# A change to a kernel

A Trainium2 kernel in Tile. Each change is traced through the code before it is run; then its result is given, and at the end why.

## The inputs

From the reference program:

~~~python
D_MODEL = 1024
BATCH = 1
SEQ = 1024
DEPTH = 1
DEC_BATCH = 1
DEC_SEQ = 1024
PAST_LEN = 128
D_MIX = D_MODEL
MLA_HEADS = 4
NOPE_DIM = 128
ROPE_DIM = 64
V_DIM = 128
QK_DIM = NOPE_DIM + ROPE_DIM
Q_LORA = 256
KV_LORA = 128
ROPE_THETA = 10000.0
Q_BLOCK = 128
MLA_WIDTH = MLA_HEADS * V_DIM
FOURIER_WIDTH = D_MIX - MLA_WIDTH
F_GROUPS = 8
F_GROUP_DIM = FOURIER_WIDTH // F_GROUPS
D_IN = Q_LORA + KV_LORA + ROPE_DIM + FOURIER_WIDTH
D_FF = int(math.ceil(8 * D_MODEL / 3 / 256) * 256)
N_MOD = 6
EPS = 1e-6
kernel_name = "hybrid_mla_fnet_adaln_encoder"
_drawn_inputs = setup_inputs
def setup_inputs(seed: int = 0) -> dict:
    key = jax.random.key(seed)
    ks = jax.random.split(key, 24)
    f32 = jnp.float32
    def nrm(k, shape, fan_in, mult=1.0):
        return jax.random.normal(k, shape, f32) * (mult * fan_in ** -0.5)
    def gain(k, shape):
        return 1.0 + 0.05 * jax.random.normal(k, shape, f32)
    return {
        "x_prompt": jax.random.normal(ks[0], (BATCH, SEQ, D_MODEL), f32),
        "x_sample": jax.random.normal(ks[1], (DEC_BATCH, DEC_SEQ, D_MODEL), f32),
        "c_prompt": jax.random.normal(ks[2], (BATCH, D_MODEL), f32),
        "c_sample": jax.random.normal(ks[3], (DEC_BATCH, D_MODEL), f32),
        "w_ada": nrm(ks[4], (DEPTH, D_MODEL, N_MOD * D_MODEL), D_MODEL, 0.5),
        "b_ada": 0.02 * jax.random.normal(ks[5], (DEPTH, N_MOD * D_MODEL), f32),
        "g_mix": gain(ks[6], (DEPTH, D_MODEL)),
        "w_in": nrm(ks[7], (DEPTH, D_MODEL, D_IN), D_MODEL),
        "g_q_lat": gain(ks[8], (DEPTH, Q_LORA)),
        "w_uq": nrm(ks[9], (DEPTH, Q_LORA, MLA_HEADS * QK_DIM), Q_LORA),
        "g_kv_lat": gain(ks[10], (DEPTH, KV_LORA)),
        "w_ukv": nrm(ks[11], (DEPTH, KV_LORA, MLA_HEADS * (NOPE_DIM + V_DIM)), KV_LORA),
        "w_four": nrm(ks[12], (DEPTH, F_GROUPS, F_GROUP_DIM, F_GROUP_DIM), F_GROUP_DIM),
        "w_out": nrm(ks[13], (DEPTH, D_MIX, D_MODEL), D_MIX),
        "g_ffn": gain(ks[14], (DEPTH, D_MODEL)),
        "w_gate": nrm(ks[15], (DEPTH, D_MODEL, D_FF), D_MODEL),
        "w_up": nrm(ks[16], (DEPTH, D_MODEL, D_FF), D_MODEL),
        "w_down": nrm(ks[17], (DEPTH, D_FF, D_MODEL), D_FF),
        "g_final": gain(ks[18], (D_MODEL,)),
    }
def setup_inputs(seed=0):
    import zlib
    import numpy as np
    out = dict(_drawn_inputs(seed))
    spreads = {}
    factors = {'b_ada': 2.799,
     'g_mix': 6.41,
     'g_q_lat': 8.0,
     'w_uq': 3.144,
     'g_kv_lat': 8.0,
     'g_ffn': 3.898}
    for name, (base, spread) in spreads.items():
        noise = np.random.default_rng([zlib.crc32(name.encode()), seed]).standard_normal(out[name].shape)
        drawn = base * np.exp(spread * noise) if base else spread * noise
        out[name] = __import__('jax').numpy.asarray(drawn.astype(out[name].dtype))
    for name, factor in factors.items():
        out[name] = (out[name] * factor).astype(out[name].dtype)
    return out
~~~

## The kernel

This version passes the check below. Parts that the changes do not touch are left out, as marked.

~~~python
import functools
import math
from contextlib import ExitStack
import numpy as np
import concourse.bass as bass
import concourse.tile as tile
from concourse import mybir
from concourse.masks import make_identity
from concourse._compat import with_exitstack
F32 = mybir.dt.float32
F32R = mybir.dt.float32r
BF16 = mybir.dt.bfloat16
# ... lines 13 to 17 left out
P = 128
D = 1024
N = 1024
NC = D // P
# ... lines 22 to 32 left out
FF = 2816
NF = FF // P
# ... lines 35 to 47 left out
def hybrid_encoder_kernel(ctx: ExitStack, tc: tile.TileContext, a: dict):
# ... lines 49 to 52 left out
    def split(hi, lo, src, eng=None):
        here["a"] = nc.scalar.copy(hi, src).ins
        here["v"] = (eng or nc.vector).tensor_tensor(out=lo, in0=src, in1=rd(hi), op=ALU.subtract).ins
    def first(early, late):
# ... lines 57 to 63 left out
    def mm3(out, lh, ll, rh, rl, first, last, cont=False):
        nc.tensor.matmul(out, lh, rh, start=first, stop=False, skip_group_check=cont)
        nc.tensor.matmul(out, lh, rl, start=False, stop=False, skip_group_check=cont)
        here["t"] = nc.tensor.matmul(out, ll, rh, start=False, stop=last, skip_group_check=cont).ins
# ... lines 68 to 101 left out
    wo_d = dram.tile([P, 4, D], F32, name="wo_d")
    wm_d = [dram.tile([P, 4, D], F32, name=f"wm_d{s}") for s in range(2)]
    wn_d = dram.tile([NY2, D], F32, name="wn_d")
# ... lines 105 to 107 left out
    fo_d = [dram.tile([N, D], F32, name=f"fo_d{s}") for s in range(2)]
    x2_d = [dram.tile([N, D], F32, name=f"x2_d{s}") for s in range(2)]
    s_d = [dram.tile([7, NF // 2, P, 512], F32, name=f"s_d{s}") for s in range(2)]
    t_d = dram.tile([4, NF // 2, P, 512], F32, name="t_d")
# ... lines 112 to 140 left out
    with ExitStack() as st:
# ... lines 142 to 144 left out
        pp = st.enter_context(tc.tile_pool(name="p1_ps", bufs=8, space=PSUM, reuse_waits="tile"))
        def bank():
            return pp.tile([P, 512], F32, tag="b", name="bank")
        def xtile():
            return w2.tile([P, D], F32, tag="x", name="xt", bufs=4)
# ... lines 150 to 199 left out
        def fold_q(wukT):
            for h in range(HEADS):
                ps = bank().rearrange("p (a b) -> p a b", a=4)
                for c in range(2):
                    nc.tensor.matmul(ps[:, c, :], wuqT[:, h, c * P : (c + 1) * P], wukT[:, h, :], start=True, stop=True)
                    nc.vector.scalar_tensor_tensor(
                        out=wq[:, c, h * P : (h + 1) * P], in0=ps[:, c, :], scalar=gq[:, c : c + 1], in1=gkvr,
# ... lines 207 to 211 left out
        def fold_out(h, wo2, wuvT, outs):
            for g in range(2):
                gs = slice(512 * g, 512 * g + 512)
                ps = bank()
                nc.tensor.matmul(ps, wuvT[:, h, :], wo2[:, h % 2, gs], start=True, stop=True)
                nc.vector.tensor_scalar(out=outs[g], in0=ps, scalar1=gq[:, 2:3], scalar2=None, op0=ALU.mult)
# ... lines 218 to 231 left out
        def extras():
            cols1 = [(2 * D, D), (5 * D, D)]
# ... lines 234 to 256 left out
            for g in range(2):
# ... lines 258 to 262 left out
                for c in range(4):
                    k, i = c // 2, c % 2
                    ps = bank()
                    for q in range(2):
                        with tc.issue_after(here["t"]):
                            nc.tensor.matmul(ps[64 * q : 64 * q + 64, :], lw[:, 2 * i + q, 64 * k : 64 * k + 64], wo4[i][:, q, gs],
                                             start=True, stop=True)
                    for s in range(2):
                        so = stile("so")
                        nc.vector.tensor_tensor(out=so, in0=ps, in1=ga[s], op=ALU.mult)
# ... lines 273 to 284 left out
        def wz_split(i, t):
            for b in range(0, 4, 2):
                split(wz_h[:, i + b : i + b + 2, :], wz_l[:, i + b : i + b + 2, :], t[:, b : b + 2, :])
        def prep_wcs(i, wf):
            ps = bank().rearrange("p (a b) -> p a b", a=4)
            for p in range(4):
                nc.tensor.matmul(ps[:, p, :], wf[:, p, (i % 2) * P : (i % 2 + 1) * P], c2, start=True, stop=True)
            for v, sl in ((ps[:, :, 0:64], slice(0, NCOS)), (ps[:, :, 64:128], slice(NZC, NCS))):
# ... lines 293 to 296 left out
            v = ps[:, :, 64:128:32].unsqueeze(1).broadcast_to([P, 3, 4, 2])
# ... lines 298 to 314 left out
        def squares(k, ms):
            for u in range(2):
                jk = w.tile([P, D], BF16, tag="junk", name="junk", bufs=1)
# ... lines 318 to 343 left out
        def flip(k, g):
# ... lines 345 to 363 left out
            if k == 0:
                gs = slice(2 * g, 2 * g + 2)
                split(st1["hh", k][:, gs], st1["hl", k][:, gs], hf[:, gs])
        def evenodd(k, root=None):
# ... lines 368 to 371 left out
            for i, op in enumerate((ALU.add, ALU.subtract)):
# ... lines 373 to 383 left out
                for g in range(2):
                    gs = slice(4 * g, 4 * g + 4)
                    split(fh[:, gs], fl[:, gs], f[:, gs])
# ... lines 387 to 424 left out
        def z_square(pz, mz):
            jk = w.tile([P, D], BF16, tag="junk", name="junk", bufs=1)
# ... lines 427 to 429 left out
        def z_out(k, u, pz, sk, rz):
# ... lines 431 to 446 left out
            split(kv[:, 0, :], kv[:, 1, :], sk[:, QL : QL + KVL])
# ... lines 448 to 454 left out
        def latents(k, u):
# ... lines 456 to 468 left out
            split(both[:, 0], both[:, 1], pl)
# ... lines 470 to 515 left out
        wo2 = [wo_load(0, wide("hf", (P, 2, D)))]
# ... lines 517 to 531 left out
        wo2.append(wo_load(1, wide("hl1", (P, 2, D))))
# ... lines 533 to 614 left out
        def pair(k):
# ... lines 616 to 623 left out
            def prepare(kk):
                scale_t(kk)
                st1["steps"] = evenodd(kk)
                next(st1["steps"])
            def between(c):
# ... lines 629 to 634 left out
                else:
                    if k + 1 < nk:
                        next(st1["steps"], None)
                        next(st1["steps"], None)
# ... lines 639 to 642 left out
            if k + 1 < nk:
                with tc.issue_after(here["zc"]):
                    next(st1["steps"], None)
# ... lines 646 to 661 left out
        def raw_tile(name):
            return wr.tile([P, NT], F32, tag="raw", name=name, bufs=8)
        for _ in range(8):
            raw_tile("raw")
# ... lines 666 to 670 left out
        def table_load(k):
            for c in range(2):
                raws[k, c] = raw_tile("raw")
                nc.sync.dma_start(raws[k, c][:, : (NT, 512)[k]], a[("tcos", "tsin")[k]][:, c, :])
        table_load(0)
        cor = raw_tile("raw")
        nc.sync.dma_start(cor[:, :NTE], a["tcor"])
        def zcos_split(s, eng=None):
            z = [wr.tile([P, 4, NCOS], F32R, tag=f"z{i}", name=f"zh{i}", bufs=1) for i in range(2)]
            for c in range(0, 4, 2):
                split(z[0][:, c : c + 2], z[1][:, c : c + 2], zc[s][:, c : c + 2, :NCOS], eng)
            return z
        def nyq_split():
            for s in range(2):
                ss = slice(NNYQ * s, NNYQ * s + NNYQ)
                split(zn[0][:, :, ss], zn[1][:, :, ss], zc[s][:, :, NCOS:])
# ... lines 687 to 690 left out
        def wm_loads(s, g, h):
            raw = [raw_tile("wraw")[:, :512] for _ in range(2)]
            for c in range(2):
                here["wraw"] = nc.sync.dma_start(raw[c], wm_d[s][:, 2 * h + c, 512 * g : 512 * g + 512]).ins
            return raw
        def wm_half(s, g, h, pool, raw=None):
# ... lines 697 to 701 left out
            raw = wm_loads(s, g, h) if raw is None else raw
            for c in range(2):
                if h == 0:
                    split(wm[0][:, c, :], wm[1][:, c, :], raw[c])
                else:
                    nc.scalar.activation(wm[0][:, c, :], raw[c], AF.Copy, scale=cmask[:, 6:7])
                    nc.vector.scalar_tensor_tensor(out=wm[1][:, c, :], in0=raw[c], scalar=cmask[:, 6:7],
# ... lines 709 to 713 left out
        split(zxs[0], zxs[1], zx)
        z0 = zcos_split(0)
        for c in range(2):
            split(tb[0][0][:, c, :], tb[0][1][:, c, :], raws[0, c])
# ... lines 718 to 731 left out
    S = {}
# ... lines 733 to 749 left out
        S[s] = (lat, ckv)
# ... lines 751 to 782 left out
    def absorb_q(s, b, h, bankf):
# ... lines 784 to 789 left out
        split(qa[0], qa[1], pq[:, :256])
        S["qa", s, b, h] = qa
    def stage3_loads():
        for tag, n, bufs in (("qp", 512, 4), ("hv", 512, 2), ("sk", 512, 2), ("gah", 512, 1), ("qa0", 256, 3), ("qa1", 256, 3),
                             ("ckv0", 1024, 1), ("ckv1", 1024, 1), ("ql0", 512, 2), ("ql1", 512, 2), ("rc", 512, 1), ("rs", 512, 1)):
# ... lines 795 to 801 left out
        for i in range(2):
            last = nc.sync.dma_start(rd(ql[i]), lat_d[0][:, i, 0:2, 0:256]).ins
        def then(out, in_):
            nonlocal last
            with tc.issue_after(last):
                last = nc.sync.dma_start(out, in_).ins
        then(rc, a["ropec"])
        then(rs, a["ropes"])
        S["ld"] = last
# ... lines 811 to 816 left out
    with ExitStack() as st:
# ... lines 818 to 820 left out
        pp = st.enter_context(tc.tile_pool(name="p2_ps", bufs=1, space=PSUM, reuse_waits="tile"))
# ... lines 822 to 828 left out
        for tag, n, bufs in (("wm010", 2, 1), ("wm110", 2, 1), ("wn1", 1, 1), ("A0", 2, 1), ("A1", 2, 1), ("B0", 2, 1), ("B1", 2, 1),
                             ("wnh", 1, 1), ("wn0", 1, 1), ("wm001", 2, 1), ("wm101", 2, 1)):
# ... lines 831 to 840 left out
        def zsplit(s, zcos=None):
# ... lines 842 to 844 left out
            with behind() if s == 0 else ExitStack():
                for c in range(0, 4, 2):
                    split(zsin[0][:, c : c + 2], zsin[1][:, c : c + 2], zs[s][:, c : c + 2, :])
            zh[s] = (zcos, zsin)
        def dft(s, mid=None):
            z = zh.pop(s)
            A = [w.tile([P, 2, 512], F32R, tag=f"A{i}", name=f"A{i}", bufs=1) for i in range(2)]
            last = [w.tile([P, 2, 2], F32R, tag=f"An{i}", name=f"An{i}", bufs=1) for i in range(2)]
            B = [w.tile([P, 2, 512], F32R, tag=f"B{i}", name=f"B{i}", bufs=1) for i in range(2)]
# ... lines 854 to 856 left out
            for q in (0, 2, 1) if s == 0 else (0, 1):
# ... lines 858 to 873 left out
                else:
                    parts = [(A[i][:, q, :], last[i][:, q, :]) for i in range(2)]
                split(parts[0][0][:, :256], parts[1][0][:, :256], pe[:m, :256])
                split(parts[0][0][:, 256:], parts[1][0][:, 256:], po[:m, :256])
                split(parts[0][1], parts[1][1], pe[:m, 256:NTE])
# ... lines 879 to 889 left out
            for q in range(2):
# ... lines 891 to 897 left out
                split(B[0][:, q, :], B[1][:, q, :], pb)
            return A, B, nyt, last
# ... lines 900 to 912 left out
        def prep_wm(s, gs, ready=None):
            wms.setdefault(s, {})
            for g in gs:
                wnr, raw = ready or prep_loads(s, g)
                wn = wn1 if ready else prep_wn(s, g, wnr)
                with ExitStack() as st:
# ... lines 919 to 921 left out
                    halves = [wm_half(s, g, h, w, raw[h]) for h in range(2)]
                    wms[s][g] = halves, list(wn)[-1]
        def fourier_out(s, ABn, j, g):
            A, B, ny, last = ABn
            (wc, wd), wn = wms[s][g]
# ... lines 927 to 929 left out
            for q in range(2):
                mm3(pa, A[0][:, q, js], A[1][:, q, js], wc[0][:, q, :], wc[1][:, q, :], q == 0, False)
# ... lines 932 to 939 left out
            if j == 0:
                pn = bank2()
                for q in range(2):
                    mm3(pn[:2, :], last[0][:, q, :], last[1][:, q, :], wc[0][:, q, :], wc[1][:, q, :], q == 0, False)
# ... lines 944 to 949 left out
        with behind():
            for c in range(2):
                split(tb[1][0][:, c, :], tb[1][1][:, c, :], raws[1, c][:, :512])
# ... lines 953 to 962 left out
        def mod2(c):
            if c + 3 < NC:
                mod2_load(c + 3)
            if c == 0:
                chunks["ps"] = bank2("d")
            wt = chunks.pop(c)
            for j in range(4):
                nc.tensor.matmul(chunks["ps"][32 * j : 32 * j + 32, :], scT[:, c, :], wt[:, j, :],
                                 start=(c == 0), stop=(c == NC - 1))
        def mod2_load(c):
            chunks[c] = wa.tile([P, 4, 512], F32, tag="wada2", name="wada2", bufs=4)
            nc.sync.dma_start(chunks[c], a["w_ada"][c * P : (c + 1) * P, 3 * D : 3 * D + 2048].rearrange("p (j n) -> p j n", n=512))
# ... lines 975 to 983 left out
        for s in range(2):
            for t in range(8):
# ... lines 986 to 1011 left out
                if s == 0:
# ... lines 1013 to 1019 left out
                    if t in (4, 6):
                        c = t // 2 - 2
                        with behind():
                            split(wq_h[:, c, :], wq_l[:, c, :], rd(wq_l[:, c, :]))
            if s == 0:
                mr = wa.tile([P, 512], F32, name="modrow2")
                def last_mod():
                    mod2(NC - 2)
                    mod2(NC - 1)
                    here["mr"] = nc.vector.tensor_copy(mr, chunks.pop("ps")).ins
# ... lines 1030 to 1037 left out
    wv = [tl.tile([P, HEADS, D], F32R, tag=f"wv{i}", name=f"wv{i}") for i in range(2)]
# ... lines 1039 to 1042 left out
    def out_load(s, b, u):
        r0 = (2 * b + u) * P
        x2 = tl.tile([P, D], F32, tag="x2", name="x2", bufs=2)
# ... lines 1046 to 1055 left out
    def norm2(s, b, u, pool):
# ... lines 1057 to 1060 left out
        xn = pool.tile([P, D], F32, tag="xn", name="xn", bufs=1)
        sq = nc.scalar.activation(xn, x2, AF.Square, scale=1.0 / 32.0, accum_out=ms[:, 0:1]).ins
        r = rstd(ms[:, 0:1], 1)
        here["n"] = sq, nc.vector.tensor_scalar(out=xn, in0=x2, scalar1=r[:, 0:1], scalar2=None, op0=ALU.mult).ins
        S["xn", s, b, u] = xn
    def flip_h(s, b, u):
        r0 = (2 * b + u) * P
        xn = S.pop(("xn", s, b, u))
        for g in range(2):
            ht = tl.tile([P, 4, P], F32, tag="ht", name="ht", bufs=2)
            pt = tbank("pht")
            for c in range(4):
                nc.tensor.transpose(pt[:, c, :], xn[:, (4 * g + c) * P : (4 * g + c + 1) * P], ident)
# ... lines 1074 to 1088 left out
    with ExitStack() as st:
        w = st.enter_context(tc.tile_pool(name="p3", bufs=1, side="right", reuse_waits="tile"))
        pp = st.enter_context(tc.tile_pool(name="p3_ps", bufs=1, space=PSUM, reuse_waits="tile"))
        st.enter_context(E0)
        st.enter_context(E3)
        def scores(s, b, h, u):
# ... lines 1095 to 1097 left out
            ps = pp.tile([P, N], F32, tag="s", name="ps_s", bufs=2)
            for g in range(2):
                gs = slice(512 * g, 512 * g + 512)
                o = ps[:, gs]
# ... lines 1102 to 1110 left out
            nc.vector.tensor_reduce(out=mx, in_=ps, axis=AX.X, op=ALU.max)
            ins = nc.vector.tensor_scalar(out=nb, in0=mx, scalar1=-SCALE, scalar2=None, op0=ALU.mult).ins
            if "late" in S:
                first(ins, S.pop("late"))
            p = w.tile([P, N], F32, tag="p", name="p", bufs=3)
            nc.scalar.activation(p, ps, AF.Exp, bias=nb, scale=SCALE, accum_out=sm)
# ... lines 1117 to 1120 left out
        def flip_p(s, b, h, u):
# ... lines 1122 to 1129 left out
            for g in range(2):
# ... lines 1131 to 1133 left out
                split(pth[:, 4 * g : 4 * g + 4, u, :], ptl[:, 4 * g : 4 * g + 4, u, :], pt)
        def values(s, b, h):
# ... lines 1136 to 1143 left out
            split(o[0][:, h, :], o[1][:, h, :], po[:, :256])
# ... lines 1145 to 1147 left out
            S["ga"] = e.tile([P, 512], F32, tag="gah", name="gah")
            nc.sync.dma_start(S["ga"], ga_d[32 * g + s, :].partition_broadcast(P))
        def comb_h(s, c):
            A = e.tile([P, 4, 512], F32, tag="lat00", name="hca")
            B = e.tile([P, 4, 512], F32, tag="lat01", name="hcb")
# ... lines 1153 to 1161 left out
        def wv_load(s, g):
            gs = slice(512 * g, 512 * g + 512)
            raw4 = (w if s == 0 else e).tile([P, 4, 512], F32, tag=f"lat{1 - s}{g}", name="wvr4")
            for h in range(HEADS):
                raw = raw4[:, h, :]
                nc.sync.dma_start(raw, wo_d[:, h, gs])
                if s == 1:
                    nc.gpsimd.tensor_tensor(out=raw, in0=raw, in1=S["ga"], op=ALU.mult)
                S["wv", h, g] = raw
# ... lines 1171 to 1174 left out
        def wv_split(i):
            h, g = i % 4, i // 4
            gs = slice(512 * g, 512 * g + 512)
            with behind():
                split(wv[0][:, h, gs], wv[1][:, h, gs], S.pop(("wv", h, g)))
# ... lines 1180 to 1195 left out
            todo[k].append(lambda i=i: add_x(i))
        for u in range(2):
            todo[60 + u].append(lambda u=u: out_load(1, 2, u))
        for k in range(nit + 4):
            if k >= nit:
                i = k - nit
                out_proj(1, 2, i // 2, i % 2)
                S["tail", i] = here["v"]
                if i == 1:
                    norm2(1, 2, 0, tl)
                    S["tail", 5], S["tail", 6] = here["n"]
            if k < nit:
                s, b, h, u = items[k]
                scores(s, b, h, u)
                nxt = items[k + 8 - k % 8] if k + 8 - k % 8 < nit else None
                i = k % 8
                if nxt is not None:
                    if i == 0 and k > 0:
                        load_q(*nxt[:2])
                    if i == 3 and nxt[1] == 0:
                        load_seq(nxt[0], w)
                    if i in (3, 4):
                        rope_q(*nxt[:2], i - 3, gbank)
                    if i in (5, 6):
                        rope_flip(*nxt[:2], i - 5, tbank)
                if u == 1 and k + 1 < nit:
                    absorb_q(*items[k + 1][:3], gbank)
            if 0 <= k - 1 < nit:
                flip_p(*items[k - 1])
                if k == nit:
                    S["tail"] = here["a"], here["v"]
            if 0 <= k - 3 < nit and (k - 3) % 2 == 1:
                values(*items[k - 3][:3])
                if k == nit + 2:
                    S["tail", 4], S["tail", 7] = here["v"], here["a"]
            m = k - 11
            if 0 <= m < 8 * NOUT:
                out_step(*divmod(m // 8, 4), m % 8)
                if m % 8 in (1, 3) and k + 1 < nit:
                    S["late"] = here["n"][1]
            for f in todo.get(k, ()):
                f()
    with ExitStack() as st:
        w = st.enter_context(tc.tile_pool(name="p5", bufs=1, reuse_waits="tile"))
        HK = (0, 5, 1, 6, 4, 3, 2)
        HSRC = {0: (0, 0), 1: (4, 0), 3: (4, 1), 4: 0, 5: 1, 6: 2, 2: 3}
# ... lines 1242 to 1249 stand in the diff
                k = HK[i]
                src = h2_d[s][:, HSRC[k][0] : HSRC[k][0] + 4, 512 * HSRC[k][1] : 512 * HSRC[k][1] + 512] \
                    if isinstance(HSRC[k], tuple) else hc_d[s][:, :, HSRC[k], :]
                if HSTAGE[s][i] is None:
# ... lines 1254 to 1259 stand in the diff
                        nc.sync.dma_start(t[:, c : c + 2, :], src[:, c : c + 2, :])
                    raw[k] = t
            ahead = 4 if s == 0 else 2
            then = {0: 4, 1: 5, 4: 6} if s == 0 else {i: i + 2 for i in range(5)}
# ... lines 1264 to 1272 stand in the diff
            for i, k in enumerate(HK):
                H[k] = [quad(f"H{k}{j}", F32R) for j in range(2)]
                for c in range(0, 4, n):
                    if HSTAGE[s][i] is None:
# ... lines 1277 to 1292 stand in the diff
                S["xn", 1, 3, u] = xn
        def sums_w(b, out, eng):
            b11, b21, b12, b22 = b
            t3, t2, t4 = (out(i) for i in range(3))
            sub(t3, b22, b12, eng)
            sub(b12, b12, b11, eng)
            sub(t2, b22, b12, eng)
            here["s"] = sub(t4, b21, t2, eng)
            return [b11, t2, b21, t3, b12, t4, b22]
        def norm3(u, jk=None):
            x2 = S.pop(("x2", 1, 3, u))
            nc.gpsimd.dma_start(x2_d[1][(6 + u) * P : (7 + u) * P, :], x2)
            ms = tiny.tile([P, 2], F32, name="ms2")
            if jk is None:
                jk = tl.tile([P, D], BF16, tag="ht", name="jk", bufs=2)
            nc.scalar.activation(jk, x2, AF.Square, scale=1.0 / 32.0, accum_out=ms[:, 0:1])
            r = rstd(ms[:, 0:1], 1)
            return lambda: nc.vector.tensor_scalar(out=S["xn", 1, 3, u], in0=x2, scalar1=r[:, 0:1], scalar2=None, op0=ALU.mult)
        def flip2(b, xn, bankf, hts):
            for g in range(4):
                pt = bankf().rearrange("p (c u t) -> p c u t", c=2, u=2)
                for c in range(2):
                    for u in range(2):
                        nc.tensor.transpose(pt[:, c, u, :], xn[u][:, (2 * g + c) * P : (2 * g + c + 1) * P], ident)
                ht = hts(g).rearrange("p (c t) -> p c t", c=2)
                for c in range(2):
                    cc = 2 * g + c
                    nc.scalar.activation(ht[:, c, :], pt[:, c].rearrange("p u t -> p (u t)"), AF.Identity,
                                         bias=sh2[1][:, cc : cc + 1], scale=s2[1][:, cc : cc + 1])
                nc.sync.dma_start(h2_d[1][:, 2 * g : 2 * g + 2, 256 * b : 256 * b + 256], ht)
        H = {}
        xb = tail.enter_context(tc.tile_pool(name="p4x", bufs=1, side="right", reuse_waits="tile"))
        prep = prep_h(H, 0, 2)
        next(prep)
        r, wc = S.pop("rgu"), quad("H41")
        after_a, after_v = S.pop("tail")
        with tc.issue_after(after_a), tc.issue_after(after_v):
            next(prep)
            next(prep)
            first(here["a"], S.pop(("tail", 5)))
            first(here["v"], S.pop(("tail", 6)))
            first(here["v"], S.pop(("tail", 2)))
# ... lines 1335 to 1341 stand in the diff
                next(prep)
        S["jk3"] = wc[:, 3, :]
        r = wc = None
        norm2(1, 2, 1, xb)
        def prep_step(n):
            with tc.issue_after(here["v"]):
                for _ in range(n):
                    next(prep, None)
        for n in range(4):
            out_proj(1, 3, n // 2, n % 2)
            if n == 1:
                norm3(0)()
            prep_step((2, 0, 0, 0)[n])
            if n == 1:
                hts = quad("H40")
                flip2(2, [S.pop(("xn", 1, 2, u)) for u in range(2)], lambda: tbank("pht").rearrange("p a b -> p (a b)"),
                      lambda g: hts[:, g, :])
                hts = None
        tail.close()
        tail.close()
        w5 = st.enter_context(tc.tile_pool(name="p5b", bufs=1, side="right", reuse_waits="tile"))
        pp = st.enter_context(tc.tile_pool(name="p5_ps", bufs=8, space=PSUM, reuse_waits="tile"))
        def bank():
            return pp.tile([P, 512], F32, tag="b", name="bank")
        def val():
            return w5.tile([P, 512], F32, tag="v", name="val", bufs=VALS)
        def hl(v):
            h = w5.tile([P, 512], F32R, tag="wh", name="wh", bufs=8)
            if "gf" not in S:
                S["gf"] = w5.tile([P, D], F32, name="gf")
                w5.tile([P, 2, 512], F32, tag="ga", name="tdb", bufs=1)
            l = w5.tile([P, 512], F32R, tag="wl", name="wl", bufs=8)
            split(h, l, v)
            return h, l
        gf, first_w = None, None
        order = [fi + half * (NF // 2) for fi in range(NF // 2) for half in range(2)]
        pending = []
        for s in range(2):
            def combos(n, first=False):
                f = order[n]
                if first and n == 1:
                    b = [val() for _ in range(4)]
# ... lines 1384 to 1393 stand in the diff
                for t, e, u in ((a11, 0, 0), (a21, 0, 1), (a12, 4, 0), (a22, 4, 1)):
                    nc.sync.dma_start(t, h2_d[s][:, c + e, 512 * u : 512 * u + 512])
                sb = val()
                add(a22, a21, a22, nc.gpsimd)
                sub(sb, a22, a11, nc.gpsimd)
                sub(a21, a11, a21, nc.gpsimd)
                sub(a12, a12, sb, nc.gpsimd)
                for i, t in enumerate((a22, sb, a21, a12)):
                    nc.gpsimd.dma_start(hc_d[s][:, c, i, :], t)
            def down_combos(f):
                wd_ = a["w_down"]
                b1 = w5.tile([P, 2, 512], F32, tag="ga", name="tdb", bufs=1)
                nc.sync.dma_start(b1, wd_[f * P : f * P + P, :].rearrange("p (a b) -> p a b", a=2))
                r2 = slice((f + NF // 2) * P, (f + NF // 2) * P + P)
                b21 = val()
                nc.sync.dma_start(b21, wd_[r2, :512])
                b22 = val()
                nc.sync.dma_start(b22, wd_[r2, 512:])
                t2 = val()
                b11, b12 = b1[:, 0, :], b1[:, 1, :]
                sub(b11, b12, b11, nc.gpsimd)
                nc.gpsimd.dma_start(t_d[1, f], b11)
                sub(t2, b22, b11, nc.gpsimd)
                nc.gpsimd.dma_start(t_d[2, f], t2)
                sub(b12, b22, b12, nc.gpsimd)
                nc.gpsimd.dma_start(t_d[3, f], b12)
                sub(b21, b21, t2, nc.gpsimd)
                nc.gpsimd.dma_start(t_d[0, f], b21)
            def prod(ps, k, wt, first):
                wh, wl = wt
                for c in range(4):
                    cs = slice(c * P, c * P + P)
                    mm3(ps, wh[:, cs], wl[:, cs], H[k][0][:, c, :], H[k][1][:, c, :], first and c == 0, c == 3, not first)
            def store_s(k, fi, v, eng):
                eng.dma_start(s_d[s][k, fi], v)
            def put_s(fi, A):
                a11, a12, a21, a22 = A[0, 0], A[0, 1], A[1, 0], A[1, 1]
                store_s(0, fi, a11, nc.sync)
                store_s(1, fi, a12, nc.sync)
                store_s(3, fi, a22, nc.sync)
                v1 = val()
                add(v1, a21, a22, nc.gpsimd)
                store_s(4, fi, v1, nc.gpsimd)
                sub(a21, a11, a21, nc.gpsimd)
                store_s(6, fi, a21, nc.gpsimd)
                v2 = val()
# ... lines 1440 to 1444 left out
            if s == 0:
                wts = [hl(w0[i]) for i in range(4)]
# ... lines 1447 to 1451 left out
            A = {}
            late = None
            for n, f in enumerate(order):
                cur, nxt = wts, []
                src = combos(n + 1, s == 0 and n == 0) if n + 1 < NF else None
# ... lines 1457 to 1459 left out
                elif s == 0 and n > 0:
# ... lines 1461 to 1463 left out
                def step(j, ps, k, first, src=src):
                    prod(ps, k, cur[j], first)
                    if s == 0 and n == 0:
                        if j == 0:
                            cur.extend(hl(v) for v in w0[4:])
                            w0.clear()
# ... lines 1470 to 1478 left out
                        if j == 3:
                            src = S["w1"] = sums_w(src, lambda i: val(), nc.vector)
                        src = S["w1"]
                        for i in ((), (), (), (0, 1), (2, 3), (4,), (5, 6))[j]:
                            nxt.append(hl(src[i]))
                        if j == 6:
                            flip2(3, [S.pop(("xn", 1, 3, u)) for u in range(2)], bank, lambda g: val())
                    elif s == 1 and n == 0:
                        if j == 2:
                            with tc.issue_after(here["u2"]):
                                S["w1"] = sums_w(src, lambda i: val(), nc.vector)
# ... lines 1490 to 1494 left out
                    elif src is not None:
                        nxt.append(hl(src[j]))
# ... lines 1497 to 1522 left out
                nc.scalar.activation(p1, p1, AF.Silu)
                nc.vector.tensor_tensor(out=u3, in0=p1, in1=u3, op=ALU.mult)
                step(6, z, 2, False)
                add(u2, z, u2, nc.vector)
                nc.vector.tensor_tensor(out=u2, in0=sg, in1=u2, op=ALU.mult)
                A[0, n % 2] = u2
                A[1, n % 2] = u3
                if n % 2 == 1:
                    late = (n // 2, A)
                    A = {}
                wts = nxt
            put_s(*late)
            ga = w5.tile([P, D], F32, tag="ga", name="ga2", bufs=1)
            if gf is None:
                gf = S["gf"]
                nc.sync.dma_start(gf, a["g_final"].partition_broadcast(P))
            for j in range(2):
                nc.sync.dma_start(ga[:, 512 * j : 512 * j + 512], ga_d[64 + 32 * j + s, :].partition_broadcast(P))
            Hn = {} if s == 0 else None
            held = []
            def prep_last():
                tags = ("H00", "H01", "H50", "H51", "H10", "H11", "H60", "H61", "H40", "H41", "H30")
                raw = {}
                def load(f):
                    raw[f] = quad(("H21", "H31")[f % 2])
                    nc.sync.dma_start(raw[f][:, 0, :], s_d[1][2, f])
                    nc.sync.dma_start(raw[f][:, 1, :], bsrc(2, f))
                load(0)
                for f, tag in enumerate(tags):
                    if f + 1 < len(tags):
                        load(f + 1)
                    yield
                    q = quad(tag, F32R)
                    for i in range(2):
                        split(q[:, 2 * i, :], q[:, 2 * i + 1, :], raw[f][:, i, :])
                        if i == 0:
                            yield
                    raw.pop(f)
                    held.append(q)
                    yield
            if s == 1:
                H.clear()
            prep1 = prep_h(Hn, 1, 1) if s == 0 else prep_last()
            def put_next(f):
                next(prep1, None)
            wd = a["w_down"]
            def bsrc(k, f):
# ... lines 1570 to 1580 stand in the diff
                    bh, bl = hl(raw[:, 1, :])
                    for t in range(4):
                        tt = slice(t * P, t * P + P)
                        mm3(ps[t], ah[:, tt], al[:, tt], bh, bl, first and f == 0, last and f == NF // 2 - 1, not first)
                    if hook is not None:
                        hook(f)
            def resid(v, t, g, ps):
                gs = slice(512 * g[1], 512 * g[1] + 512)
                r0 = 512 * g[0] + P * t
                xr = val()
                nc.gpsimd.dma_start(xr, x2_d[s][r0 : r0 + P, gs])
                nc.vector.tensor_tensor(out=v, in0=(v if ps is None else ps), in1=ga[:, gs], op=ALU.mult)
                add(v, v, xr, nc.gpsimd)
            m, me = {}, {}
            def first_squares(half, t, v):
                m[half, t] = tiny.tile([P, 2], F32, name=f"ms_{half}")
                me[half, t] = tiny.tile([P, 1], F32, name=f"me_{half}")
                jk = val()
                nc.scalar.activation(jk, v, AF.Square, scale=1.0 / 32.0, accum_out=m[half, t][:, 0:1])
                nc.gpsimd.tensor_scalar(out=me[half, t], in0=m[half, t][:, 0:1], scalar1=EPS, scalar2=None, op0=ALU.add)
            def last_part(half, t, v, g, ps, z, m=m, me=me, ga=ga):
                nc.vector.tensor_tensor(out=z, in0=ps, in1=ga[:, 512 * g : 512 * g + 512], op=ALU.mult)
                add(v, v, z, nc.vector)
                nc.scalar.activation(z, v, AF.Square, scale=1.0 / 32.0, accum_out=m[half, t][:, 1:2])
                return rstd(m[half, t][:, 1:2], 1, me[half, t])
            def rows_out(v0, v1, half, g, ps, s=s, last_part=last_part):
                rr = {}
                def scale(t):
                    for j, v in enumerate((v0[t], v1[t])):
                        nc.vector.scalar_tensor_tensor(out=v, in0=v, scalar=rr[t][:, 0:1], in1=gf[:, 512 * j : 512 * j + 512],
                                                       op0=ALU.mult, op1=ALU.mult)
                def store(t):
                    r0 = 512 * half + P * t
                    for j, v in enumerate((v0[t], v1[t])):
                        nc.gpsimd.dma_start(ys[s][r0 : r0 + P, 512 * j : 512 * j + 512], v)
                    v0[t] = v1[t] = None
                def at(i):
                    if 0 <= i - 3 < 4:
                        store(i - 3)
                    if 0 <= i - 2 < 4:
                        scale(i - 2)
                    if i < 4:
                        rr[i] = last_part(half, i, (v0, v1)[g][i], g, ps[i], val())
                        ps[i] = None
                return [functools.partial(at, i) for i in range(7)]
            def hooks(todo, also=None):
                def at(f):
                    if also is not None:
                        also(f)
                    if todo:
                        with behind():
                            todo.pop(0)()
                return at
            X = [bank() for _ in range(4)]
            Y = [bank() for _ in range(4)]
            prod2(X, 0, True, True)
            p1 = [val() for _ in range(4)]
            for t in range(4):
                nc.scalar.copy(p1[t], X[t])
            prod2(Y, 5, True, True, put_next)
            u2 = [val() for _ in range(4)]
            for t in range(4):
                add(u2[t], Y[t], p1[t], nc.vector)
            prod2(X, 1, False, True, put_next)
            c11 = [val() for _ in range(4)]
            for t in range(4):
                resid(c11[t], t, (0, 0), X[t])
            prod2(Y, 6, False, True, put_next)
            u3 = [val() for _ in range(4)]
            for t in range(4):
                add(u3[t], Y[t], p1[t], nc.vector)
            Z = [bank() for _ in range(4)]
            def early0(t):
                resid(u2[t], t, (0, 1), None)
                first_squares(0, t, c11[t])
            def early1(t):
                add(u3[t], Z[t], u3[t], nc.vector)
                resid(u3[t], t, (1, 1), None)
            def early2(t):
                first_squares(1, t, u3[t])
                if s == 1:
                    nc.vector.tensor_tensor(out=c11[t], in0=c11[t], in1=gf[:, :512], op=ALU.mult)
            prod2(Z, 4, True, True, hooks([functools.partial(early0, t) for t in range(4)]
                                          + [functools.partial(resid, p1[t], t, (1, 0), None) for t in range(4)],
                                          put_next if s == 1 else None))
            for _ in prep1:
                pass
            prod2(Y, 3, False, True, hooks([functools.partial(early1, t) for t in range(4)]
                                           + [functools.partial(early2, t) for t in range(4)]))
            steps = rows_out(p1, u3, 1, 0, Y)
            if s == 1:
                ext = quad("H20")
                for t in range(4):
                    tt = slice(t * P, t * P + P)
                    for f, q in enumerate(held):
                        mm3(Z[t], q[:, 0, tt], q[:, 1, tt], q[:, 2, :], q[:, 3, :], False, f == NF // 2 - 1, True)
                        if steps and f % 3 == 2:
                            steps.pop(0)()
                    r = last_part(0, t, u2[t], 1, Z[t], ext[:, t, :])
                    nc.vector.tensor_tensor(out=u2[t], in0=u2[t], in1=gf[:, 512:], op=ALU.mult)
                    for g, v in enumerate((c11[t], u2[t])):
                        nc.vector.tensor_scalar(out=v, in0=v, scalar1=r[:, 0:1], scalar2=None, op0=ALU.mult)
                        nc.sync.dma_start(ys[1][P * t : P * t + P, 512 * g : 512 * g + 512], v)
                break
            def first_combos(f):
                if f == NF // 2 - 2:
                    S["w0"] = combos(0)
            prod2(Z, 2, False, True, hooks(steps, first_combos))
            first_w = [hl(v) for v in S.pop("w0")]
            pending = rows_out(c11, u2, 0, 1, Z)
            X = Y = Z = None
            H = Hn
def _slots():
    ev, od = np.arange(0, 256, 2), np.arange(1, 256, 2)
    t = np.concatenate([ev, [256], 512 - ev[1:], od, 512 - od])
    m = (N - t) % N
    m[0] = 512
    return np.concatenate([t, m])
def _constants():
    slots = _slots()
    f4 = np.float32
    inv = f4(1.0) / (f4(10000.0) ** (np.arange(0, ROPE, 2, dtype=f4) / f4(ROPE)))
    ang = (slots.astype(f4)[:, None] * inv[None, :].astype(f4)).astype(f4)
    c, s = np.cos(ang).astype(f4), np.sin(ang).astype(f4)
    ropec = np.concatenate([c, c], 1).reshape(8, P, ROPE).transpose(1, 0, 2)
    ropes = np.concatenate([-s, s], 1).reshape(8, P, ROPE).transpose(1, 0, 2)
    l = np.arange(32)
    cc = np.arange(GD)
    ch = np.cos(2 * np.pi * cc[:, None] * l[None, :] / GD) / 256.0
    ch[:, 0] *= 0.5
    sh = np.sin(2 * np.pi * cc[:, None] * l[None, :] / GD) / 256.0
    sh[:, 0] = np.cos(np.pi * cc) / 256.0
    c2 = np.zeros((P, P))
    for b in range(2):
        c2[64 * b : 64 * b + 64, 32 * b : 32 * b + 32] = ch
        c2[64 * b : 64 * b + 64, 64 + 32 * b : 64 + 32 * b + 32] = sh
    t = np.concatenate([slots[0:P], slots[2 * P : 3 * P]]).astype(np.int64)
    ke = np.concatenate([slots[:256], [512]]).astype(np.int64)
    ko = slots[256:512].astype(np.int64)
    tcos = np.zeros((256, NT))
    tcos[:, :257] = np.cos(2 * np.pi * ((t[:, None] * ke[None, :]) % N) / N)
    tcos[:, NTE:] = np.cos(2 * np.pi * ((t[:, None] * ko[None, :]) % N) / N)
    tsin = np.sin(2 * np.pi * ((t[:, None] * np.concatenate([ke[:256], ko])[None, :]) % N) / N)
    tsin[0, 256:] = 2 - ko % 4
    tcor = np.zeros((P, NTE))
    tcor[0, :257] = -(ke % 4)
    cmask = np.zeros((P, 7))
    cmask[0:16, 0] = 1
    cmask[16:24, 1] = 1
    cmask[0:8, 2] = 1
    cmask[16:24, 2] = 1
    cmask[8:16, 3] = 1
    cmask[24:48, 0:2] = cmask[0:24, 0:2]
    cmask[24:48, 4:6] = cmask[0:24, 2:4]
    cmask[:, 6] = np.arange(P) % 32 != 0
    r = {
        "ropec": ropec, "ropes": ropes, "c2": c2, "cmask": cmask,
# ... lines 1738 to 1740 left out
def _layout(i):
    slots = _slots()
# ... lines 1743 to 1751 left out
    for s in range(2):
        for j, o in enumerate((2 * D, 2 * D + 512, 5 * D, 5 * D + 512)):
# ... lines 1754 to 1756 left out
    wgu = np.stack([sq["w_gate"], sq["w_up"]]).reshape(2, NC, P, NF, P).transpose(0, 3, 2, 1, 4)
    r = {
# ... lines 1759 to 1768 left out
        "w4": w4t, "w_out": sq["w_out"], "wgu": wgu, "w_down": sq["w_down"], "g_final": np.asarray(i["g_final"]),
# ... lines 1770 to 1774 left out
def kernel(**inputs):
# ... lines 1776 to 1783 left out
    for i in range(2):
        aps[f"y{i}"] = nc.dram_tensor(f"out_{i}_dram", (N, D), F32, kind="ExternalOutput").ap()
# ... lines 1786 to 1790 left out
~~~

## The check

Each version is built for the chip and then run in the instruction-level simulator with its race detector on. The run must end, and the outputs must be finite and agree with the reference within bounds. A version can fail by a data race, a semaphore race, a deadlock, NaN or inf, wrong values, a read of memory that it has not written, or a refusal by the build. The simulator fills memory that was never written with NaN and refuses most reads of bytes that still belong to an earlier tile. Tile gives a tile its slot at its first write; tiles of one tag take their slots in the order in which the code first writes them, while other ready work may be reordered; a deadlock over slots is found when the kernel is built.

## Change 1, to the kernel above

~~~diff
--- before.py
+++ after.py
@@ -1242,8 +1242,10 @@
         HSTAGE = (("H20", "H21", "H30", "H31", "H20", "H21", "X0"), ("H20", "H21", "H30", "H31", "H30", "H20", None))
         def quad(tag, dt=F32):
             return w.tile([P, 4, 512], dt, tag=tag, name=tag, bufs=1)
+        def slot(i, name="draw"):
+            return w.tile([P, 2, 512], F32, tag=f"X{i % 4}", name=name, bufs=1)
         for tag in ("H20", "X0", "X1", "H21", "H30", "H31", "H00", "H41", "H01", "H50", "H51", "H10", "H11", "H40", "H60", "H61"):
-            quad(tag)
+            quad(tag) if tag[0] == "H" else [slot(2 * int(tag[1]) + i) for i in range(2)]
         def prep_h(H, s, n):
             raw = {}
             def load(i):
@@ -1254,6 +1256,10 @@
                     raw[k] = [val() for _ in range(4)]
                     for c in range(4):
                         nc.sync.dma_start(raw[k][c], src[:, c, :])
+                elif HSTAGE[s][i] == "X0":
+                    raw[k] = [slot(c, "hx") for c in range(2)]
+                    for c in range(2):
+                        nc.sync.dma_start(raw[k][c], src[:, 2 * c : 2 * c + 2, :])
                 else:
                     t = quad(HSTAGE[s][i])
                     for c in (0, 2):
@@ -1264,9 +1270,9 @@
             for i in range(ahead):
                 load(i)
                 if s == 0 and i == 0:
-                    S["rgu"] = w.tile([P, 2, 1024], F32, tag="X0", name="rgu0", bufs=1)
+                    S["rgu"] = [slot(j, "rgu0") for j in range(2)]
                     for j in range(2):
-                        nc.sync.dma_start(S["rgu"][:, j, :], a["wgu"][j, 0])
+                        nc.sync.dma_start(S["rgu"][j].rearrange("p a b -> p (a b)"), a["wgu"][j, 0])
                     x3_load()
             if s == 0:
                 yield
@@ -1277,16 +1283,16 @@
                         for cc in range(c, c + n):
                             split(H[k][0][:, cc, :], H[k][1][:, cc, :], raw[k][cc])
                     else:
-                        split(H[k][0][:, c : c + n, :], H[k][1][:, c : c + n, :], raw[k][:, c : c + n, :])
+                        rk = raw[k][c // 2] if HSTAGE[s][i] == "X0" else raw[k][:, c : c + n, :]
+                        split(H[k][0][:, c : c + n, :], H[k][1][:, c : c + n, :], rk)
                     if c + n == 4:
                         raw.pop(k)
                         if i in then:
                             load(then[i])
                     yield
         def x3_load():
-            X1 = quad("X1").rearrange("p a b -> p (a b)")
             for u in range(2):
-                xn = X1[:, D * u : D * u + D]
+                xn = slot(2 + u, "xn3").rearrange("p a b -> p (a b)")
                 x2 = tl.tile([P, D], F32, tag="o0", name="x3", bufs=3) if u == 0 else xn
                 nc.sync.dma_start(x2, fo_d[1][(6 + u) * P : (7 + u) * P, :])
                 S["x2", 1, 3, u] = x2
@@ -1335,7 +1341,7 @@
             first(here["v"], S["tail", 4])
             first(here["a"], S.pop(("tail", 7)))
         with tc.issue_after(S.pop(("tail", 4))):
-            w0 = sums_w([r[:, 0, :512], r[:, 0, 512:], r[:, 1, :512], r[:, 1, 512:]], lambda i: wc[:, i, :], nc.vector)
+            w0 = sums_w([r[i // 2][:, i % 2, :] for i in range(4)], lambda i: wc[:, i, :], nc.vector)
             first(here["s"], S["tail", 3])
             with tc.issue_after(S.pop(("tail", 3))):
                 next(prep)
@@ -1384,10 +1390,10 @@
                     for i, t in enumerate(b):
                         nc.sync.dma_start(t, a["wgu"][i // 2, f][:, 4 * (i % 2) : 4 * (i % 2) + 4, :].rearrange("p c m -> p (c m)"))
                     return b
-                r = w.tile([P, 2, 1024], F32, tag=f"X{n % 2}", name="rgu", bufs=1)
+                r = [slot(2 * n + i, "rgu") for i in range(2)]
                 for i in range(2):
-                    nc.sync.dma_start(r[:, i, :], a["wgu"][i, f])
-                b = [r[:, 0, :512], r[:, 0, 512:], r[:, 1, :512], r[:, 1, 512:]]
+                    nc.sync.dma_start(r[i].rearrange("p a b -> p (a b)"), a["wgu"][i, f])
+                b = [r[i // 2][:, i % 2, :] for i in range(4)]
                 return b if n == 1 and s == 1 else sums_w(b, lambda i: val(), nc.vector if n == 0 else nc.gpsimd)
             def comb_h(s, c):
                 a11, a21, a12, a22 = (val() for _ in range(4))
@@ -1570,11 +1576,11 @@
                 r1 = slice(f * P, f * P + P)
                 r2 = slice((f + NF // 2) * P, (f + NF // 2) * P + P)
                 return {0: wd[r1, :512], 1: wd[r2, :512], 2: wd[r2, 512:], 3: t_d[0, f], 4: t_d[1, f], 5: t_d[2, f], 6: t_d[3, f]}[k]
+            turn = [0]
             def prod2(ps, k, first, last, hook=None):
                 for f in range(NF // 2):
-                    if f % 2 == 0:
-                        raw2 = w.tile([P, 2, 2, 512], F32, tag=f"X{f // 2 % 2}", name="draw", bufs=1)
-                    raw = raw2[:, f % 2]
+                    raw = slot(turn[0])
+                    turn[0] += 1
                     nc.sync.dma_start(raw[:, 0, :], s_d[s][k, f])
                     nc.sync.dma_start(raw[:, 1, :], bsrc(k, f))
                     ah, al = hl(raw[:, 0, :])
~~~

### Trace

1. The diff, hunk by hunk.
 - `slot(i)` is new: a [P,2,512] F32 tile (4 KiB per partition), tag `X{i % 4}`, bufs=1. The opening tag loop makes slots 0,1 for "X0" and 2,3 for "X1".
 - `load` gains an "X0" branch that fills two slots named `hx`.
 - `S["rgu"]` becomes the two tiles slot(0) and slot(1), with DMAs through a flattened view.
 - The split in `prep_h` reads through a new local `rk`.
 - `x3_load` uses slot(2) and slot(3) in place of the halves of X1.
 - `sums_w` takes `r[i // 2][:, i % 2, :]`.
 - `combos(n)` takes slot(2n) and slot(2n+1).
 - `prod2` takes one slot per f from a counter `turn`, which is created once per s.

2. Space. Before, X0 and X1 were 2 × 8 KiB. Now X0..X3 are 4 × 4 KiB = 16 KiB. The opening loop names them where X0 and X1 stood, so the total does not grow.

3. Does the element order of `rgu` hold? Before, `r[:, 0, :512]`, `r[:, 0, 512:]`, `r[:, 1, :512]`, `r[:, 1, 512:]`. Now i=0..3 gives r[0][:,0], r[0][:,1], r[1][:,0], r[1][:,1]. The flattening `"p a b -> p (a b)"` puts columns 0..511 in a=0 and 512..1023 in a=1, so the values are the same. The operands stay F32 [P,512] in SBUF, legal for the same vector and GpSimd operations.

4. `hx`, s=0, i=6. `n` is 2, so c is 0 and 2, and `raw[k][c // 2]` is tile 0 and tile 1, each [P,2,512], against `H[k][0][:, c : c + 2, :]`. The sources `src[:, 2 * c : 2 * c + 2, :]` for c=0,1 give chunks 0-1 and 2-3. The shapes agree. For s=1 no HSTAGE entry is "X0", and None keeps its own branch. Is `hx` ahead of a reader of `rgu`? The old quad("X0") had to await every reader of the whole 8 KiB tile, and each new half awaits only its own readers, so no wait is added there.

5. `rk` keeps a view after `raw.pop(k)`, while `load(then[i])` can take the same staging tag (H20 and H21 at s=0). Could that hold back the release? A release depends on the tile's accessors. The passing code also has a case: at s=1 `ga` (bufs=1) is created and written while the default argument of the earlier `last_part` still names the old one. The suspicion has no support in the printed lines.

6. `x3_load`. For u=1, `x2` is slot(3) and the DMA fills it. For u=0, `x2` is the `o0` tile, and slot(2) is first written by the `tensor_scalar` of `norm3(0)()`, whose `out=S["xn", 1, 3, u]` covers all 1024 columns. Both are read by `flip2(3, ...)` at n=0, j=6. The next users of X2 and X3 are `combos(3)`, called at n=2, later in the code. That order holds.

7. `combos` in the main loop. n=1 at s=0 uses `val()`. n=2 takes slots 4,5 = X0,X1; n=3 takes 6,7 = X2,X3; n=4 takes X0,X1 again. This repeats the former alternation of X0 and X1. At n+1=21 the slots are 42,43 = X2,X3. No new overlap arises.

8. `prod2`, first trips. `turn` starts at 0, so f=0 → X0, f=1 → X1, f=2 → X2, f=3 → X3, f=4 → X0. Each raw tile is read by its own `hl` calls in the same trip, before its tag returns four trips later. Since NF // 2 = 11, the first call ends with turn = 11, and the second starts at 11 → X3. The counter runs across calls, whereas the old tag `f // 2 % 2` restarted in each call.

9. Does another user of an X tag live across a trip of `prod2`? One is printed: `first_combos`, hooked on `prod2(Z, 2, ...)` at s=0. It runs `S["w0"] = combos(0)` when `f == NF // 2 - 2`, which is f=9. `combos(0)` takes slot(0) and slot(1), so X0 and X1, DMAs the weights there, and returns through `sums_w` the list `[b11, t2, b21, t3, b12, t4, b22]`. Here b11 and b21 are the halves of the X0 tile and b12 and b22 those of X1. They are read by `first_w = [hl(v) for v in S.pop("w0")]`, after `prod2` has returned.

10. What does the remaining trip, f=10, take? Before the change it took `X{10 // 2 % 2}` = X1, while `combos(0)` held X0, so there was no clash. Now the calls before this one at s=0 are products 0, 5, 1, 6, 4 and 3: six calls × 11 = 66 turns. In the seventh, f=0 uses 66 → X2, f=8 uses 74 → X2, f=9 uses 75 → X3, and f=10 uses 76 → 76 % 4 = 0 → X0. That is the tag holding b11 and b21.

11. Follow f=10. Its `raw` tile is first written by `nc.sync.dma_start(raw[:, 0, :], s_d[s][k, f])`. X0 has bufs=1, so this write needs the release of the `rgu` tile of `combos(0)`. That release depends on all accessors, including the `split` reads of b11 and b21 in the later `hl(v)`.

12. Can those later splits run first and free X0? `hl(v)` writes new `wh` and `wl` tiles. Tiles of one tag are first written in code order, and the `ah, al` and `bh, bl` tiles of f=10 come before those of `first_w` in the same tags. Their splits need the raw data of f=10. The cycle is: raw DMA of f=10 → release of X0 → `hl` of `first_w` → turn in `wh`/`wl` → `hl` of f=10 → raw DMA of f=10. Eight buffers of `wh` and `wl` do not alter the order of first writes. Could it be a stale read instead? Tile holds the new first write until the old tile's release, so the bytes are not overwritten early; the builder meets the slot cycle.

13. The remaining place is s=1. Its `turn` starts again at 0, no `first_combos` runs (`break` comes first), and the printed `prep_last` stages in H21 and H31. No second conflict appears there.

14. Forecast. The split halves, shapes and data order hold. The continuing counter gives the last trip of product 2 at s=0 the tag X0 just after `combos(0)` took it for data needed after the loop. The cycle does not depend on timing, so a deadlock over slots, found when the kernel is built, should come before any numerical result.

Verdict before the run: it deadlocks (chance of passing: 4 in 100).

### Result

The version deadlocked.

~~~text
DeadlockException: Deadlock detected!
Tile ga2_17431 (needed by I-17432, InstDMACopy from kernel.py::1546) is waiting for a slot of tag 'ga' of pool 'p5b' (bufs=1); all of that tag's slots are held by ga2_12034.
Tile H31_17729 (needed by I-17731, InstDMACopy from kernel.py::1555) is waiting for a slot of tag 'H31' (without tag= or offset=, a tile's tag is its name) of pool 'p5' (bufs=1); all of that tag's slots are held by H31_12875.
Tile H21_17726 (needed by I-17728, InstDMACopy from kernel.py::1555) is waiting for a slot of tag 'H21' (without tag= or offset=, a tile's tag is its name) of pool 'p5' (bufs=1); all of that tag's slots are held by H21_12997.
Tile draw_14113 (needed by I-14114, InstDMACopy from kernel.py::1584) is waiting for a slot of tag 'X0' of pool 'p5' (bufs=1); all of that tag's slots are held by rgu_14102.
Tile rgu_14349 (needed by I-14351, InstDMACopy from kernel.py::1395) is waiting for a slot of tag 'X1' of pool 'p5' (bufs=1); all of that tag's slots are held by rgu_14103.
Tile rgu_14514 (needed by I-14516, InstDMACopy from kernel.py::1395) is waiting for a slot of tag 'X2' of pool 'p5' (bufs=1); all of that tag's slots are held by rgu_14164.
Tile rgu_14515 (needed by I-14517, InstDMACopy from kernel.py::1395) is waiting for a slot of tag 'X3' of pool 'p5' (bufs=1); all of that tag's slots are held by rgu_14165.
If the tiles on a line above must be live at the same time, raise bufs= for their tag or give some of them another tag.
  line 1792, in kernel: with _tile.TileContext(nc) as tc:
~~~

## Trying a fix

Steps 10 to 12 found this: `draw_14113`, trip f=10 of product 2 at s=0, waits for X0, held by `rgu_14102` of `combos(0)`. The 77th turn must land on X2 or X3; starting `turn` at 2 supplies that and keeps the rotation.

~~~diff
--- before.py
+++ after.py
@@ -1577,5 +1577,5 @@
                 r2 = slice((f + NF // 2) * P, (f + NF // 2) * P + P)
                 return {0: wd[r1, :512], 1: wd[r2, :512], 2: wd[r2, 512:], 3: t_d[0, f], 4: t_d[1, f], 5: t_d[2, f], 6: t_d[3, f]}[k]
-            turn = [0]
+            turn = [2]
             def prod2(ps, k, first, last, hook=None):
                 for f in range(NF // 2):
~~~

In the seventh call f=8, 9 and 10 now take turns 76, 77 and 78, so X0, X1 and X2. `combos(0)` waits for X0 and X1 readers that stand before it, and f=10 takes X2. At both s, the first trip waits for X2 from `combos(21)`, whose splits are earlier in the code. Space is unchanged. The remaining risk is a fault in the split halves or the left-out lines that the deadlock hid. Chance of passing: 88 in 100.

The patched version passed the check.

The run confirms that starting `turn` at 2 cures the fault for the check and that the split halves, `hx` and `xn3` pass with it; no run tested those hunks alone, and the patched version was not run on a chip. "must land on X2 or X3" holds only while `combos(0)` keeps X0 and X1. `combos(0)` waits for the readers of f=8 and f=9, as in the kernel before the change, where both trips lay in the X0 tile that it took next.

## Why change 1 failed

The rule that decides the case is that tiles of one tag are first written in code order, which the check's description states. A tile read only after a loop therefore cannot give up its single slot to a trip inside that loop, when the trip's own `wh` and `wl` tiles must be written ahead of that read's.

Before the change, `f // 2 % 2` restarted in each call and gave f=10 X1, while `combos(0)` held only X0.

On a chip. The build stops while the instructions are being ordered, so no program exists and nothing reaches a chip.

The trace in hindsight. The forecast was right, by the real cause. Step 10 decided it, just after step 9 had found `combos(0)` on X0 and X1. Step 12 rested on the first-write order of `wh` and `wl`, which the deadlock bears out.

Step 5 closed on a likeness to `ga` in the passing code, a thin reason; the patched version keeps `rk` and passes, which settles that doubt. The split into halves, the `hx` staging and the `xn3` slots also stand unchanged in that version.

To carry over. When buffers picked by a per-call index become picked by a counter that runs across calls, carry the count to the trip after each hook that takes tags from the same set by its own index. Check that the trip's single-buffer tag is not held by a tile whose last read must itself wait for that trip, as a read after the loop does here.
